# A change to a kernel

A Trainium2 kernel in Tile. Each change is traced through the code before it is run; then its result is given, and at the end why.

## The inputs

From the reference program:

~~~python
D_MODEL = 1024
BATCH = 1
SEQ = 256
DEPTH = 1
PLE_DIM = 256
MLA_HEADS = 8
QK_NOPE_DIM = 64
QK_ROPE_DIM = 32
V_HEAD_DIM = 64
Q_LORA_RANK = 384
KV_LORA_RANK = 256
ROPE_THETA = 10000.0
Q_BLOCK = 128
CONV_CHANNELS = 512
CONV_WIDTH = 31
MLA_WIDTH = MLA_HEADS * V_HEAD_DIM
D_MIX = MLA_WIDTH + CONV_CHANNELS
IN_PROJ_DIM = Q_LORA_RANK + KV_LORA_RANK + QK_ROPE_DIM + 2 * CONV_CHANNELS
D_FF = 2816
FFN_CONV_WIDTH = 3
NORM_EPS = 1e-6
DEPTH_2 = 2
CHUNK = 64
N_META = 16
DIFF_HEADS = 4
DIFF_HEAD_DIM = 64
DIFF_V_DIM = 2 * DIFF_HEAD_DIM
FOX_HEADS = 8
FOX_HEAD_DIM = 64
DIFF_QK_W = DIFF_HEADS * 2 * DIFF_HEAD_DIM
DIFF_V_W = DIFF_HEADS * DIFF_V_DIM
FOX_W = FOX_HEADS * FOX_HEAD_DIM
EVEN_IN_W = 2 * DIFF_QK_W + DIFF_V_W + 3 * FOX_W + FOX_HEADS
EVEN_MIX_W = DIFF_V_W + FOX_W
RET_HEADS = 4
RET_QK_DIM = D_MODEL // RET_HEADS
RET_V_DIM = 2 * RET_QK_DIM
RET_QK_W = RET_HEADS * RET_QK_DIM
RET_V_W = RET_HEADS * RET_V_DIM
RET_IN_W = 2 * RET_QK_W + 2 * RET_V_W
def setup_inputs(seed=0):
    out = dict(first_inputs(seed))
    for name, value in second_inputs(seed + 1).items():
        if name != "x":
            out[name + "_2"] = value
    return out
def setup_inputs(seed=0):
    import zlib
    import numpy as np
    out = dict(_drawn_inputs(seed))
    spreads = {}
    factors = {'g_q_a': 4.571,
     'g_kv_a': 3.035,
     'conv_b': 3.192,
     'conv_ln_b': 17.382,
     'ffn_dw_b': 8.0,
     'g_ple': 3.215,
     'diff_lambda_2': 5.55,
     'diff_subln_g_2': 35.53,
     'conv_ln_g': 2.726}
    for name, (base, spread) in spreads.items():
        noise = np.random.default_rng([zlib.crc32(name.encode()), seed]).standard_normal(out[name].shape)
        drawn = base * np.exp(spread * noise) if base else spread * noise
        out[name] = __import__('jax').numpy.asarray(drawn.astype(out[name].dtype))
    for name, factor in factors.items():
        out[name] = (out[name] * factor).astype(out[name].dtype)
    return out
~~~

## The kernel

This version passes the check below. Parts that the changes do not touch are left out, as marked.

~~~python
import math
from contextlib import ExitStack
import numpy as np
import concourse.bass as bass
import concourse.tile as tile
from concourse import mybir
from concourse._compat import with_exitstack
F32 = mybir.dt.float32
F32R = mybir.dt.float32r
I32 = mybir.dt.int32
AF = mybir.ActivationFunctionType
ALU = mybir.AluOpType
AX = mybir.AxisListType
P = 128
T = 256
NM = 16
T2 = T + NM
TX = T2 + 2
D = 1024
KD = D // P
DFF = 2816
KF1 = DFF // P
KF2 = 4096 // P
UB = 8
NEG = -1.0e30
LOW = 1500
LG = 3
LATE0 = 2
LATE1 = 2
WOL = 3
XL_ = 4
SMB = 5
UB_U = 3
TB_T = 4
TB_E = 3
PT = 17
EVEN_ORDER = (
# ... lines 38 to 40 left out
EVEN_START = {
# ... lines 42 to 46 left out
ALPHA = 4.0 ** 0.25
MLA_SCALE = 96.0 ** -0.5
LAM_INIT = 0.8 - 0.6 * math.exp(0.0)
COLS = [
    ("g_mix_pre", 8), ("g_q_a", 3), ("g_kv_a", 2), ("conv_w", 124), ("conv_b", 4),
    ("conv_ln_g", 4), ("conv_ln_b", 4), ("dw_w", 66), ("dw_b", 22),
    ("ln_g00", 8), ("ln_g01", 8), ("ln_g10", 8), ("ln_b00", 8), ("ln_b01", 8), ("ln_b10", 8),
    ("f_bias", 1), ("inv_freq", 1), ("turn", 1), ("phase", 1), ("sign", 1),
]
OFF = {}
_o = 0
for _n, _c in COLS:
    OFF[_n] = _o
    _o += _c
NCOLS = _o
ROWS = ["g_mix_post", "g_ffn_pre", "g_ffn_post", "g_ple", "ln_g11", "ln_b11"]
class Weights:
    def __init__(self, nc, wall, raw_p, h_p, l_p, ahead=1):
        self.nc, self.wall = nc, wall
        self.raw_p, self.h_p, self.l_p = raw_p, h_p, l_p
        self.ahead = ahead
        self.n_units = wall.shape[0]
        self.loaded = 0
        self.units = {}
        self.pos = 0
    def _load(self):
        nc, u = self.nc, self.loaded
        raw = self.raw_p.tile([P, UB * P], F32, tag="wraw", name="wraw")
        h = self.h_p.tile([P, UB * P], F32R, tag="wh", name="wh")
        lo = self.l_p.tile([P, UB * P], F32R, tag="wl", name="wl")
# ... lines 77 to 86 left out
        self.loaded += 1
    def take(self, n, width=1):
        out = []
        for _ in range(n):
            u, o = divmod(self.pos, UB)
            while self.loaded <= min(u + self.ahead, self.n_units - 1):
                self._load()
            h, lo = self.units[u]
            s = slice(o * P, (o + width) * P)
            out.append((h[:, s], lo[:, s]))
            self.pos += width
            self.units.pop(u - 12, None)
        return out
@with_exitstack
def tile_kernel(ctx: ExitStack, tc: tile.TileContext, A: dict, out: bass.AP, dbg=None, stop=None):
    nc = tc.nc
    PE, ACT, DVE, POOL = nc.tensor, nc.scalar, nc.vector, nc.gpsimd
    const = ctx.enter_context(tc.tile_pool(name="const", bufs=1))
    raw_p = ctx.enter_context(tc.tile_pool(name="raw_p", bufs=4))
    h_p = ctx.enter_context(tc.tile_pool(name="h_p", bufs=5))
    l_p = ctx.enter_context(tc.tile_pool(name="l_p", bufs=5))
    slot = ctx.enter_context(tc.tile_pool(name="slot", bufs=8))
    act1 = ctx.enter_context(tc.tile_pool(name="act1", bufs=1))
    tmp = ctx.enter_context(tc.tile_pool(name="tmp", bufs=4))
    sm_p = ctx.enter_context(tc.tile_pool(name="sm_p", bufs=2))
    tiny = ctx.enter_context(tc.tile_pool(name="tiny", bufs=2))
    psA = ctx.enter_context(tc.tile_pool(name="psA", bufs=3, space=bass.MemoryType.PSUM))
    psS = ctx.enter_context(tc.tile_pool(name="psS", bufs=2, space=bass.MemoryType.PSUM))
    psT = ctx.enter_context(tc.tile_pool(name="psT", bufs=2, space=bass.MemoryType.PSUM))
    psO = ctx.enter_context(tc.tile_pool(name="psO", bufs=1, space=bass.MemoryType.PSUM))
    W = Weights(nc, A["wall"], raw_p, h_p, l_p)
    def S(name, shape=None, dt=F32):
        return slot.tile(shape or [P, 8, T2], dt, tag="S", name=name)
    def Z(name, shape=None, dt=F32):
        return act1.tile(shape or [P, 8, T2], dt, tag="Z", bufs=2, name=name)
    def acc():
        return psA.tile([P, 512], F32, tag="acc", name="acc")
    def ps_s():
        return psS.tile([P, 512], F32, tag="ps", name="ps")
    def ps_t():
        return psT.tile([P, 512], F32, tag="pt", name="pt")
    def ps_o():
        return psO.tile([P, 512], F32, tag="po", name="po")
    def tt(n=T2, tag="t", bufs=TB_T):
        bufs = TB_E if tag == "e" else bufs
        return tmp.tile([P, n], F32, tag=tag, bufs=bufs, name=tag)
    def uu(n=512):
        return tmp.tile([P, n], F32, tag="u", bufs=UB_U, name="u")
    def col(n, name, bufs=2):
        return tiny.tile([P, n], F32, tag=name, bufs=bufs, name=name)
    def sm_t():
        return sm_p.tile([P, 416], F32, tag="sm", bufs=SMB, name="sm")
    def dump(name, ap):
        if dbg is not None and name in dbg:
            nc.sync.dma_start(out=dbg[name], in_=ap)
    active = []
    def start(gen):
        active.append(gen)
    def tick():
        for g in list(active):
            if next(g, "end") == "end":
                active.remove(g)
    def drain():
        while active:
            tick()
    xT = S("xT", [P, KD, T])
    cols = const.tile([P, NCOLS], F32, name="cols")
# ... lines 154 to 156 left out
    ident = const.tile([P, P], F32, name="ident")
# ... lines 158 to 168 left out
    ones = const.tile([P, P], F32, name="ones")
    DVE.memset(ones, 1.0)
    nhalf = const.tile([P, 8], F32, name="nhalf")
    POOL.memset(nhalf, -0.5)
    def C(name, i=0, n=1):
        o = OFF[name] + i
        return cols[:, o:o + n]
    def split(x, h, lo):
        ACT.copy(h, x)
        DVE.tensor_sub(lo, x, h.bitcast(F32))
    def split_g(x, g, h, lo):
        ACT.activation(h, x, AF.Copy, scale=g)
        DVE.scalar_tensor_tensor(lo, x, g, h.bitcast(F32), op0=ALU.mult, op1=ALU.subtract)
    def mm3(o, w, x, start, stop):
        wh, wl = w
        xh, xl = x
        PE.matmul(o, lhsT=wh, rhs=xh, start=start, stop=False)
        PE.matmul(o, lhsT=wh, rhs=xl, start=False, stop=False)
        PE.matmul(o, lhsT=wl, rhs=xh, start=False, stop=stop)
    def mm3x(o, w, x, start, stop):
        wh, wl = w
        xh, xl = x
        PE.matmul(o, lhsT=xh, rhs=wh, start=start, stop=False)
        PE.matmul(o, lhsT=xh, rhs=wl, start=False, stop=False)
        PE.matmul(o, lhsT=xl, rhs=wh, start=False, stop=stop)
    def wstat(n, k, x):
        o = acc()
        for kk in range(k):
            (w,) = W.take(1)
            mm3(o[:, :n], w, x(kk), kk == 0, kk == k - 1)
        return o
    def rpow(dst, src, mul, eps):
        n = src.shape[-1]
        v = col(8, "rpow", 4)[:, :n]
        DVE.tensor_scalar(v, src, mul, eps, op0=ALU.mult, op1=ALU.add)
        POOL.tensor_tensor(dst, v, nhalf[:, :n], ALU.pow)
    def bcast(ps, c, sl, isl=slice(0, P)):
        PE.matmul(ps[:, sl], lhsT=c.to_broadcast([P, P]), rhs=ident[:, isl], start=True, stop=True)
    def bcast256(c2, ps):
        for t in range(2):
            bcast(ps, c2[:, t:t + 1], slice(t * P, (t + 1) * P))
        return ps[:, :T]
    def colsum(ps, ci, src, tiles):
        for i, t0 in enumerate(tiles):
            PE.matmul(ps[:, ci + i:ci + i + 1], lhsT=src[:, t0:t0 + P], rhs=ones[:, 0:1],
                      start=True, stop=True)
    def rows(*names):
        t = S("rows", [P, 2, D])
        for i, n in enumerate(names):
            nc.sync.dma_start(out=t[:, i, :], in_=A["rows"][ROWS.index(n)].partition_broadcast(P))
        return t[:, 0, :], t[:, 1, :]
    def xsteps(k, x, banks, ncols=2):
        for kk in range(k):
            ws = W.take(ncols, 4)
            for t in range(2):
                for c in range(ncols):
                    mm3x(banks[t][c], ws[c], x(kk, t), kk == 0, False)
            yield
    def xlast(k, n, x, banks, ncols=2):
        ws = [W.take(ncols, 4) for _ in range(n)]
        for t in range(2):
            for c in range(ncols):
                for i in range(n):
                    mm3x(banks[t][c], ws[i][c], x(k - n + i, t), k == n and i == 0, i == n - 1)
            yield t
    def token_rstd(srcs, n, eps):
        sq = col(4, "tsq")
        for c, s in enumerate(srcs):
            junk = tmp.tile([P, 512], F32, tag="junk", bufs=1, name="junk")
            ACT.activation(junk, s, AF.Square, accum_out=sq[:, c:c + 1])
        DVE.tensor_add(sq[:, 2:3], sq[:, 0:1], sq[:, 1:2])
        r = col(1, "trs")
        rpow(r, sq[:, 2:3], 1.0 / n, eps)
        return r
    def to_T(src, c, h, lo, s):
        pt = ps_t()
        for i in range(4):
            PE.transpose(pt[:, i * P:(i + 1) * P], src[:, i * P:(i + 1) * P], ident)
        split(pt.rearrange("p (a b) -> p a b", b=P), h[:, 4 * c:4 * c + 4, s], lo[:, 4 * c:4 * c + 4, s])
    low = lambda: tc.high_priority(offset=-LOW)
    XH = act1.tile([P, KD, TX], F32R, tag="XH", name="XH")
    XL = act1.tile([P, KD, TX], F32R, tag="XL", name="XL")
    W._load()
    xtok = Z("xtok", [P, 2, D])
# ... lines 253 to 256 left out
    def xb1(kk):
        return XH[:, kk, :T], XL[:, kk, :T]
    conv = S("conv", [P, 2168])
    cpad = conv[:, 0:1144].rearrange("p (a t) -> p a t", a=4)
    cv = conv[:, 1144:2168].rearrange("p (a t) -> p a t", a=4)
    POOL.memset(cpad[:, :, 0:30], 0.0)
    PADC = 30
    dg = Z("dg", [P, PT, P])
    def conv_dve(j, i0, n, first):
        a = cv[:, j, :]
        w = C("conv_w", j * 31, 31)
        for i in range(i0, i0 + n):
            if first and i == i0:
                DVE.tensor_scalar(a, cpad[:, j, i:i + T], w[:, i:i + 1], C("conv_b", j), op0=ALU.mult, op1=ALU.add)
            else:
                DVE.scalar_tensor_tensor(a, cpad[:, j, i:i + T], w[:, i:i + 1], a, op0=ALU.mult, op1=ALU.add)
            yield
    def conv_pool(j, n):
        a = cv[:, j, :]
        w = C("conv_w", j * 31, 31)
        ACT.activation(a, cpad[:, j, 0:T], AF.Identity, scale=w[:, 0:1], bias=C("conv_b", j))
        for i in range(1, n):
            p = tt(T, "e")
            ACT.activation(p, cpad[:, j, i:i + T], AF.Copy, scale=w[:, i:i + 1])
            POOL.tensor_add(a, a, p)
    def run(*gens):
        gens = list(gens)
        while gens:
            for g in list(gens):
                if next(g, "end") == "end":
                    gens.remove(g)
    ss = col(4, "ss")
    for t in range(2):
        for c in range(2):
            junk = tmp.tile([P, 512], F32, tag="junk", bufs=1, name="junk")
# ... lines 292 to 315 left out
    TWO_PI = 2.0 * math.pi
    c1 = 6.28125
    c2 = float(np.float32(round((TWO_PI - c1) * 2 ** 19) / 2 ** 19))
# ... lines 319 to 326 left out
    DVE.tensor_scalar(n1, n0, 12582912.0, None, op0=ALU.add)
    DVE.tensor_scalar(n1, n1, -12582912.0, None, op0=ALU.add)
    for cc in (c1, c2, c3):
        DVE.scalar_tensor_tensor(ang, n1, -cc, ang, op0=ALU.mult, op1=ALU.add)
    DVE.tensor_scalar(ang, ang, C("phase"), 3.1415925, op0=ALU.add, op1=ALU.min)
    DVE.tensor_scalar(ang, ang, -3.1415925, C("sign"), op0=ALU.max, op1=ALU.mult)
    ACT.activation(trig, ang, AF.Sin)
    trigF = S("trigF", [P, 2, T])
    POOL.memset(trigF, 1.0)
    ACT.copy(trigF[64:128, 0, :], trig[64:128])
    ACT.copy(trigF[0:64, 1, :], trig[0:64])
    trig1 = tt(T)
    DVE.tensor_mul(trig1, trig, rstd1)
    def latent(j, hl, gname, sq):
        pk = wstat(T, KD, xb1)
        split_g(pk[:, :T], C(gname, j), hl[:, 0, j, :], hl[:, 1, j, :])
        if j == 0:
            ACT.activation(sq, pk[:, :T], AF.Square)
        else:
            q = tt(T, "g", 2)
            ACT.activation(q, pk[:, :T], AF.Square)
            DVE.tensor_add(sq, sq, q)
    def latent_rstd(sq, n, name, scale=1.0):
        pst = ps_o()
        colsum(pst, 0, sq, (0, P))
        v = col(2, "lv")
        DVE.tensor_mul(v, pst[:, 0:2], r1sq)
        w = col(2, "lw")
        rpow(w, v, 1.0 / n, 1e-6)
        r = col(2, name)
        DVE.scalar_tensor_tensor(r, w, scale, r1, op0=ALU.mult, op1=ALU.mult)
        return r
# ... lines 359 to 369 left out
    latent(1, qH, "g_q_a", qsq)
    ACT.copy(rkv_bc, bcast256(rkv, ps_s()))
    latent(2, qH, "g_q_a", qsq)
    kT = S("kT", [P, 8, T])
    qT = S("qT", [P, 8, T])
    vt = S("vt", [P, 2, 512])
    psel = ps_s()
    PE.matmul(psel[:, :T], lhsT=sel, rhs=kr, start=True, stop=True)
    kTv = kT.rearrange("p (a b) t -> p a b t", b=2)
    ACT.copy(kTv[64:128, :, 0, :], psel[64:128, :T].unsqueeze(1).to_broadcast([64, 4, T]))
    ACT.copy(kTv[0:64, :, 1, :], psel[0:64, :T].unsqueeze(1).to_broadcast([64, 4, T]))
    for j in range(4):
# ... lines 382 to 386 left out
    for kk in range(2):
# ... lines 388 to 393 left out
    FQ = trigF
# ... lines 395 to 401 left out
    mixH = S("mixH", [P, 8, T], F32R)
    mixL = S("mixL", [P, 8, T], F32R)
    TP = (slice(0, P), slice(P, 3 * P))
    mla_o = {}
    def mla_head(h):
        sc = ps_s()
        PE.matmul(sc[:, 0:P], lhsT=qT[:, h, 0:P], rhs=kT[:, h, 0:P], start=True, stop=True)
        PE.matmul(sc[:, P:3 * P], lhsT=qT[:, h, P:T], rhs=kT[:, h, :], start=True, stop=True)
        sm = sm_t()
        st = col(8, "mst", 4)
        for i, s in enumerate(TP):
            DVE.tensor_tensor_reduce(sm[:, s], sc[:, s], cmask[:, s], 1.0, NEG, op0=ALU.add,
                                     op1=ALU.max, accum_out=st[:, i:i + 1])
        DVE.tensor_scalar(st[:, 2:4], st[:, 0:2], -1.0, None, op0=ALU.mult)
        for i, s in enumerate(TP):
            ACT.activation(sm[:, s], sm[:, s], AF.Exp, bias=st[:, 2 + i:3 + i],
                           accum_out=st[:, 4 + i:5 + i])
        DVE.reciprocal(st[:, 6:8], st[:, 4:6])
        for i, s in enumerate(TP):
            POOL.tensor_scalar(sm[:, s], sm[:, s], st[:, 6 + i:7 + i], None, op0=ALU.mult)
        yield
        yield
        pt = ps_t()
        for i in range(3):
            PE.transpose(pt[:, i * P:(i + 1) * P], sm[:, i * P:(i + 1) * P], ident)
        pts = sm_p.tile([P, 384], F32, tag="pts", bufs=3, name="pts")
        ACT.copy(pts, pt[:, :384])
        yield
        e = h % 2
        if e == 0:
            mla_o[h // 2] = ps_o()
        o = mla_o[h // 2][64 * e:64 * e + 64]
        vs = slice(64 * h, 64 * h + 64)
        PE.matmul(o[:, 0:T], lhsT=vt[:, 0, vs], rhs=pts[:, 0:T], start=True, stop=False)
        PE.matmul(o[:, P:T], lhsT=vt[:, 1, vs], rhs=pts[:, T:384], start=False, stop=True)
        if e:
            split(mla_o[h // 2][:, :T], mixH[:, h // 2, :], mixL[:, h // 2, :])
    for h in range(8):
        ps = wstat(T, 3, lambda kk: (qH[:, 0, kk, :], qH[:, 1, kk, :]))
        DVE.tensor_mul(qT[:, h, :], ps[:, :T], FQ[:, h % 2, :])
        tick()
        start(mla_head(h))
    tick()
    g_post, g_fpre = rows("g_mix_post", "g_ffn_pre")
    banks = [[acc(), acc()], [acc(), None]]
    wo = xsteps(KD - WOL, lambda kk, t: (mixH[:, kk, t * P:(t + 1) * P], mixL[:, kk, t * P:(t + 1) * P]), banks)
    tick()
    tick()
    drain()
    banks[1][1] = ps_o()
    for _ in range(min(4, KD - WOL)):
        next(wo)
    gg = S("gg", [P, D])
    POOL.tensor_mul(gg, g_post, g_fpre)
    xg = S("xg", [P, 2, D])
    for t in range(2):
        POOL.tensor_mul(xg[:, t, :], xtok[:, t, :], g_fpre)
    pT = S("pT", [P, 2, T])
    nc.sync.dma_start(out=pT, in_=A["pT"])
    pHL = S("pHL", [P, 2, 2, T], F32R)
    split(pT, pHL[:, 0], pHL[:, 1])
    csq = S("csq", [P, 4, T])
    cs = tt(T, "rb", 2)
    cq = tt(T, "rb", 2)
    for j in (0, 2, 1, 3):
        ACT.activation(csq[:, j, :], cv[:, j, :], AF.Square)
        if j == 2:
            POOL.tensor_add(cs, cv[:, 0, :], cv[:, 2, :])
            POOL.tensor_add(cq, csq[:, 0, :], csq[:, 2, :])
        elif j:
            DVE.tensor_add(cs, cs, cv[:, j, :])
            DVE.tensor_add(cq, cq, csq[:, j, :])
    pst = ps_t()
    colsum(pst, 0, cs, (0, P))
    colsum(pst, 2, cq, (0, P))
    st = col(16, "cst", 1)
    DVE.tensor_scalar(st[:, 0:4], pst[:, 0:4], 1.0 / 512, None, op0=ALU.mult)
    DVE.tensor_mul(st[:, 4:6], st[:, 0:2], st[:, 0:2])
    DVE.tensor_sub(st[:, 6:8], st[:, 2:4], st[:, 4:6])
    DVE.tensor_scalar(st[:, 6:8], st[:, 6:8], 0.0, 1e-6, op0=ALU.max, op1=ALU.add)
    POOL.tensor_tensor(st[:, 8:10], st[:, 6:8], nhalf[:, 0:2], ALU.pow)
    DVE.tensor_mul(st[:, 10:12], st[:, 0:2], st[:, 8:10])
    rc_bc = tt(T)
    mr_bc = tt(T)
    ACT.copy(rc_bc, bcast256(st[:, 8:10], ps_t()))
    ACT.copy(mr_bc, bcast256(st[:, 10:12], ps_t()))
    for j in range(4):
        DVE.tensor_mul(cv[:, j, :], cv[:, j, :], rc_bc)
        DVE.tensor_sub(cv[:, j, :], cv[:, j, :], mr_bc)
        ACT.activation(cv[:, j, :], cv[:, j, :], AF.Silu, scale=C("conv_ln_g", j), bias=C("conv_ln_b", j))
        split(cv[:, j, :], mixH[:, 4 + j, :], mixL[:, 4 + j, :])
    dump("mixH", mixH.bitcast(F32))
    dump("mixL", mixL.bitcast(F32))
    for _ in wo:
        pass
    e_t = S("e", [P, 2, D])
    h1 = Z("h1", [P, 2, D])
    r2 = col(2, "r2")
    def ple(t, ps):
        s = slice(t * P, (t + 1) * P)
        for kk in range(2):
            for c in range(2):
                mm3x(ps[c], wple[2 * kk + c], (pHL[:, 0, kk, s], pHL[:, 1, kk, s]), kk == 0, kk == 1)
    wple, ple_ps = None, []
    for t in xlast(KD, WOL, lambda kk, t: (mixH[:, kk, t * P:(t + 1) * P], mixL[:, kk, t * P:(t + 1) * P]), banks):
        r = token_rstd(banks[t], D, 1e-6)
        hgs = []
        for c in range(2):
            s = slice(512 * c, 512 * c + 512)
            hg = uu()
            DVE.scalar_tensor_tensor(hg, banks[t][c], r, gg[:, s], op0=ALU.mult, op1=ALU.mult)
            DVE.tensor_add(hg, hg, xg[:, t, s])
            hgs.append(hg)
        for c in range(2):
            s = slice(512 * c, 512 * c + 512)
            DVE.scalar_tensor_tensor(h1[:, t, s], banks[t][c], r, g_post[:, s], op0=ALU.mult, op1=ALU.mult)
            POOL.tensor_add(h1[:, t, s], h1[:, t, s], xtok[:, t, s])
        if t == 1:
            wple = W.take(4, 4)
            ple_ps.append([ps_s(), ps_s()])
            ple(0, ple_ps[0])
        for c in range(2):
            to_T(hgs[c], c, XH, XL, slice(t * P, (t + 1) * P))
        sq = col(4, "hsq")
        for c in range(2):
            junk = tmp.tile([P, 512], F32, tag="junk", bufs=1, name="junk")
            ACT.activation(junk, h1[:, t, 512 * c:512 * c + 512], AF.Square, accum_out=sq[:, c:c + 1])
        DVE.tensor_add(sq[:, 2:3], sq[:, 0:1], sq[:, 1:2])
        rpow(r2[:, t:t + 1], sq[:, 2:3], 1.0 / D, 1e-6)
    ple_ps.append([acc(), acc()])
    ple(1, ple_ps[1])
    dump("h1", h1)
    g_ple, g_fpost = rows("g_ple", "g_ffn_post")
    r2_bc = act1.tile([P, T2], F32, tag="mu", name="r2_bc")[:, :T]
    hid = []
# ... lines 537 to 540 left out
        ACT.activation(y, gs, AF.Identity, scale=C("dw_w", 3 * m + 2), bias=C("dw_b", m))
# ... lines 542 to 549 left out
    for m in range(KF1):
# ... lines 551 to 557 left out
        if m == 1:
            for t in range(2):
                r = token_rstd(ple_ps[t], D, 1e-6)
                for c in range(2):
                    s = slice(512 * c, 512 * c + 512)
                    DVE.scalar_tensor_tensor(e_t[:, t, s], ple_ps[t][c], r, g_ple[:, s], op0=ALU.mult, op1=ALU.mult)
            dump("e", e_t)
    def xhid(kk, t):
        s = slice(t * P, (t + 1) * P)
        return hid[kk // 4][:, 0, kk % 4, s], hid[kk // 4][:, 1, kk % 4, s]
    banks = [[acc(), acc()], [acc(), ps_o()]]
    for _ in xsteps(KF1 - XL_, xhid, banks):
        pass
    h2 = Z("h2", [P, 2, D])
    GH = S("GH", [P, KD, T], F32R)
    GL = S("GL", [P, KD, T], F32R)
    meta = const.tile([P, KD, NM], F32, name="meta")
# ... lines 575 to 577 left out
    def h2_part(t):
        r = token_rstd(banks[t], D, 1e-6)
        for c in range(2):
            s = slice(512 * c, 512 * c + 512)
            DVE.scalar_tensor_tensor(h2[:, t, s], banks[t][c], r, g_fpost[:, s], op0=ALU.mult, op1=ALU.mult)
            DVE.tensor_add(h2[:, t, s], h2[:, t, s], h1[:, t, s])
    def h2_T(t):
        for c in range(2):
            to_T(h2[:, t, 512 * c:512 * c + 512], c, GH, GL, slice(t * P, (t + 1) * P))
# ... lines 587 to 616 left out
    def xb2(kk):
        return XH[:, kk, :T2], XL[:, kk, :T2]
# ... lines 619 to 631 left out
    mixH = S("mixH", [P, 8, T2], F32R)
    mixL = S("mixL", [P, 8, T2], F32R)
    hp = Z("hp", [P, KD, T2])
    g08 = const.tile([P, P], F32, name="g08")
    lam = const.tile([P, 1], F32, name="lam")
    R0, R1 = slice(NM, NM + P), slice(NM + P, T2)
    PARTS = (slice(0, 144), slice(144, 416))
    MP = (slice(0, NM),)
    def lam_prep():
        DVE.tensor_scalar(g08, tab[:, 1664:1792], 1.0 - LAM_INIT, None, op0=ALU.mult)
        lp = tt(P)
        lv = tab[:, 1792:2048].rearrange("p (a b d) -> p a b d", a=2, b=2)
        DVE.tensor_mul(lp.rearrange("p (a d) -> p a d", a=2), lv[:, :, 0, :], lv[:, :, 1, :])
        ls = col(4, "ls", 1)
        DVE.reduce_sum(ls[:, 0:2], lp.rearrange("p (a d) -> p a d", a=2), axis=AX.X)
        ACT.activation(ls[:, 2:4], ls[:, 0:2], AF.Exp)
        DVE.tensor_scalar(lam, ls[:, 2:3], ls[:, 3:4], LAM_INIT, op0=ALU.subtract, op1=ALU.add)
    def to_V(vT, dst01, dstm):
        pt = ps_t()
        PE.transpose(pt[:, 0:P], vT[:, R0], ident)
        PE.transpose(pt[:, P:2 * P], vT[:, R1], ident)
        PE.transpose(pt[0:NM, 2 * P:3 * P], vT[:, 0:NM], ident)
        dst01(pt[:, 0:2 * P].rearrange("p (a b) -> p a b", a=2))
        DVE.tensor_copy(dstm, pt[0:NM, 2 * P:3 * P])
    def scores(sc, q, k):
        PE.matmul(sc[:, 0:144], lhsT=q[:, R0], rhs=k[:, 0:144], start=True, stop=True)
        PE.matmul(sc[:, 144:416], lhsT=q[:, R1], rhs=k[:, 0:T2], start=True, stop=True)
    def softmax_exp(sc, bias, parts, st, i0):
        n = len(parts)
        sm = sm_t()
        for i, s in enumerate(parts):
            DVE.tensor_tensor_reduce(sm[:, s], sc[:, s], bias[i], 1.0, NEG, op0=ALU.add, op1=ALU.max,
                                     accum_out=st[:, i0 + i:i0 + i + 1])
        DVE.tensor_scalar(st[:, i0 + 4:i0 + 4 + n], st[:, i0:i0 + n], -1.0, None, op0=ALU.mult)
        for i, s in enumerate(parts):
            ACT.activation(sm[:, s], sm[:, s], AF.Exp, bias=st[:, i0 + 4 + i:i0 + 5 + i],
                           accum_out=st[:, i0 + 8 + i:i0 + 9 + i])
        DVE.reciprocal(st[:, i0 + 12:i0 + 12 + n], st[:, i0 + 8:i0 + 8 + n])
        return sm
    def st16():
        return col(16, "st", 6)
    def ptm_t():
        return sm_p.tile([NM, 512], F32, tag="ptm", bufs=2, name="ptm")
    def p_T(pd, ptm_ps):
        pt = ps_t()
        PE.transpose(pt[:, 0:P], pd[:, 16:144], ident)
        PE.transpose(pt[:, P:2 * P], pd[:, 160:288], ident)
        PE.transpose(pt[:, 2 * P:3 * P], pd[:, 288:416], ident)
        PE.transpose(ptm_ps[0:NM, 0:P], pd[:, 0:16], ident)
        PE.transpose(ptm_ps[0:NM, P:2 * P], pd[:, 144:160], ident)
        pts = sm_p.tile([P, 384], F32, tag="pts", bufs=3, name="pts")
        ACT.copy(pts, pt[:, :384])
        return pts
    def dbias(h):
        b = tab[:, h * T2:(h + 1) * T2]
        return (b[:, P:T2], b)
    def diff_head(h):
        st = [st16(), st16()]
        sms = []
# ... lines 691 to 703 left out
        pm_ = ps_s()
        pts = p_T(sm0, pm_)
# ... lines 706 to 716 left out
        jk = tmp.tile([P, 512], F32, tag="junk", bufs=1, name="junk")
# ... lines 718 to 726 left out
        pt = ps_t()
        for i in range(2):
            PE.transpose(pt[:, i * P:(i + 1) * P], os_[:, i * P:(i + 1) * P], ident)
        split(pt[:, :T], mixH[:, h, NM:T2], mixL[:, h, NM:T2])
    def meta_T(pd):
        pt = ps_t()
        PE.transpose(pt[0:NM, 0:P], pd[:, 0:NM], ident)
        ptm = ptm_t()
        ACT.copy(ptm[:, 0:P], pt[0:NM, 0:P])
        return ptm
    def diff_meta():
        st = [st16(), st16()]
        sms = []
# ... lines 740 to 759 left out
        jk = tmp.tile([P, 512], F32, tag="junk", bufs=1, name="junk")
# ... lines 761 to 766 left out
        pt = ps_t()
# ... lines 768 to 770 left out
    def fox_pair(j):
        sms = []
        for e in range(2):
            st = st16()
            sc = ps_s()
            h = 2 * j + e
            scores(sc, qf[0:66, h, :], kf[0:66, h, :])
            sm = softmax_exp(sc, (fmask[:, P:T2], fmask), PARTS, st, 0)
            for i, s in enumerate(PARTS):
                POOL.tensor_scalar(sm[:, s], sm[:, s], st[:, 12 + i:13 + i], None, op0=ALU.mult)
            sms.append(sm)
        yield
        yield
        pm_ = ps_s()
        pts = [p_T(sms[e], pm_[:, e * 256:(e + 1) * 256]) for e in range(2)]
        ptm = ptm_t()
        ACT.copy(ptm, pm_[0:NM, :])
        yield
        po = ps_o()
        for e in range(2):
# ... lines 791 to 797 left out
        st = st16()
# ... lines 799 to 803 left out
        sm = softmax_exp(sc, (fmeta,), MP, st, 0)
# ... lines 805 to 818 left out
    def v_flush():
        while vT_prev:
            j, vT = vT_prev.pop()
            s = slice(j * P, (j + 1) * P)
            to_V(vT, lambda v: ACT.copy(V01[:, :, s], v), Vm[0:NM, s])
    def v_block(j):
        ps = wstat(T2, KD, xb2)
        v_flush()
        vT = tt(T2, "g", 2)
        ACT.copy(vT, ps[:, :T2])
        vT_prev.append((j, vT))
    def forget():
        ps = wstat(T2, KD, xb2)
        fx = tt(T2)[0:8]
        ACT.activation(fx, ps[0:8, :T2], AF.Identity, bias=C("f_bias")[0:8])
        fa = tt(T2)[0:8]
        DVE.scalar_tensor_tensor(fa, fx, -1.0, fx, op0=ALU.mult, op1=ALU.max)
        ACT.activation(fa, fa, AF.Exp, scale=-1.0)
        ACT.activation(fa, fa, AF.Ln, bias=ones[0:8, 0:1])
        DVE.scalar_tensor_tensor(fx, fx, 0.0, fa, op0=ALU.min, op1=ALU.subtract)
        return fx
    def forget_cum(lf):
        pt = ps_t()
# ... lines 842 to 856 left out
    def dq_block(h):
        ps = wstat(T2, KD, xb2)
        ACT.mul(dqk[:, 0, h, :], ps[:, :T2], 0.125)
    def dk_block(h):
        ps = wstat(T2, KD, xb2)
        DVE.tensor_copy(dqk[:, 1, h, :], ps[:, :T2])
    def fq_block(j):
        ps = wstat(T2, KD, xb2)
        ACT.mul(qf[0:64, 2 * j, :], ps[0:64, :T2], 0.125)
        ACT.mul(qf[0:64, 2 * j + 1, :], ps[64:128, :T2], 0.125)
    def fk_block(j):
        ps = wstat(T2, KD, xb2)
        DVE.tensor_copy(kf[0:64, 2 * j, :], ps[0:64, :T2])
        DVE.tensor_copy(kf[0:64, 2 * j + 1, :], ps[64:128, :T2])
# ... lines 871 to 875 left out
        elif kind in ("dv", "fv"):
# ... lines 877 to 902 left out
    class LN:
        def __init__(self, g, b, lo, eps=1e-5):
            self.g, self.b, self.lo = g, b, lo
            self.n = T2 - lo
            self.z = Z("z", [P, KD, T2])
            self.s = act1.tile([P, T2], F32, tag="lns", name="lns")
            self.q = act1.tile([P, T2], F32, tag="lnq", name="lnq")
            self.pend = []
            self.step = 0
# ... lines 912 to 943 left out
        def spread(self):
            lo, st = self.lo, self.st
            tiles = (NM, NM + P) if lo else (0, P, T2 - P)
            self.mu = act1.tile([P, T2], F32, tag="mu", name="mu")
            self.rs = act1.tile([P, T2], F32, tag="rs", name="rs")
# ... lines 949 to 957 left out
        def residual(self):
            if not self.res:
                return
            k = self.res.pop(0)
            v = self.z[:, k, self.lo:T2]
            POOL.tensor_sub(v, v, self.mu[:, self.lo:T2])
            POOL.tensor_mul(v, v, self.rs[:, self.lo:T2])
            ACT.activation(hp[:, k, self.lo:T2], v, AF.Identity, scale=C(self.g, k), bias=C(self.b, k))
# ... lines 966 to 971 left out
            def evac():
                gb = col(2, "gbc", 3)
                ACT.copy(gb, ps[:, n:n + 2])
                u = tt(T2, "e")[:, :n]
                DVE.scalar_tensor_tensor(u, self.mu[:, lo:T2], gb[:, 0:1], ps[:, :n], op0=ALU.mult, op1=ALU.add)
                DVE.tensor_mul(u, u, self.rs[:, lo:T2])
                fin(u, gb[:, 1:2])
# ... lines 979 to 989 left out
    def wstat_late(k, late, x, n, each):
        ps = [acc() for _ in range(LG)]
        for a, b in ((0, k - late), (k - late, k)):
            for m in range(LG):
                for kk in range(a, b):
                    (w,) = W.take(1)
                    mm3(ps[m][:, :n], w, x(kk), kk == 0, kk == k - 1)
                if a:
                    each(m, ps[m])
        for m in range(LG, KD):
            each(m, wstat(n, k, x))
    def ffn1(ln, lo):
        n = T2 - lo
        hid = []
        for m in range(KF2):
            if m % 4 == 0:
                hid.append(S("hid", [P, 2, 4, n], F32R))
            def fin(r, b, m=m):
                ACT.activation(r, r, AF.Relu, bias=b)
                ACT.activation(r, r, AF.Square)
                split(r, hid[m // 4][:, 0, m % 4, :], hid[m // 4][:, 1, m % 4, :])
            ln.product(lo, fin)
        return hid
# ... lines 1013 to 1022 left out
    RV = [S("rv", [P, D * 2]), S("rv", [P, D * 2])]
    RVm = S("rvm", [P, D * 2])
    for m in range(8):
        ln.product(NM, lambda u, b, m=m: ACT.activation(rq_t[:, m, :], u, AF.Identity, bias=b))
# ... lines 1027 to 1034 left out
        st = sm_t()
# ... lines 1036 to 1053 left out
        st, stm = ret_s[h]
# ... lines 1055 to 1075 left out
        rb = tt(T2, "rb", 2)[:, :T]
# ... lines 1077 to 1079 left out
    def rv_flush():
        while rv_pend:
            m, vT = rv_pend.pop(0)
            s = slice(m * P, (m + 1) * P)
            def both(v):
                ACT.copy(RV[0][:, s], v[:, 0])
                DVE.tensor_copy(RV[1][:, s], v[:, 1])
            to_V(vT, both, RVm[0:NM, s])
    def rv_fin(m, u, b):
        vT = tt(T2, "g", 2)
        ACT.activation(vT, u, AF.Identity, bias=b)
        rv_pend.append((m, vT))
    def rg_fin(h, v, u, b):
        ot, rb = ret_o[h]
        ACT.activation(u, u, AF.Silu, bias=b)
        on = tt(T2, "os", 2)[:, :T]
        DVE.tensor_mul(on, ot[:, v, :], rb)
        DVE.tensor_mul(on, on, u)
        split(on, yHL[h][:, 0, v, :], yHL[h][:, 1, v, :])
    RET_START = {4: 0, 9: 1, 13: 2, 18: 3}
# ... lines 1100 to 1115 left out
        ln.product(NM, lambda u, b, h=h, v=v: rg_fin(h, v, u, b))
# ... lines 1117 to 1132 left out
    gr = Z("gr", [P, 2, D])
    for i, n in enumerate(("ln_g11", "ln_b11")):
        nc.sync.dma_start(out=gr[:, i, :], in_=A["rows"][ROWS.index(n)].partition_broadcast(P))
    banks = [[acc(), acc()], [acc(), ps_o()]]
    for _ in xsteps(KF2 - XL_, xhid, banks):
        pass
    for t in xlast(KF2, XL_, xhid, banks):
        bs = col(12, "bs").rearrange("p (a b) -> p a b", a=2)
        for c in range(2):
# ... lines 1142 to 1158 left out
def _blk(w):
    k, m = w.shape
    return w.reshape(k // P, P, m // P, P)
def _wstat(w):
    return _blk(w).transpose(2, 0, 1, 3).reshape(-1, P, P)
def _xstat(w):
    return _blk(w).transpose(0, 2, 1, 3).reshape(-1, P, P)
def _late(w, late):
    b = _blk(w).transpose(2, 0, 1, 3)
    k = b.shape[1] - late
    return np.concatenate([b[:LG, :k].reshape(-1, P, P), b[:LG, k:].reshape(-1, P, P), b[LG:].reshape(-1, P, P)])
def _fm(v):
    return np.ascontiguousarray(v.reshape(-1, P).T)
def host(i):
# ... lines 1173 to 1190 left out
    gu = np.stack([gate.reshape(KF1, KD, P, P), up.reshape(KF1, KD, P, P)], 1).reshape(-1, P, P)
# ... lines 1192 to 1195 left out
            for k, h in EVEN_ORDER]
    parts = [
        _wstat(np.concatenate(first, 1)), _wstat(kb), _xstat(vb), _wstat(np.concatenate(qb, 1)),
        _xstat(i["w_o"][0]), _xstat(i["w_ple_proj"][0]), gu, _xstat(i["w_ffn_down"][0]),
        _xstat(plg[:, :512]), _xstat(plg[:, 512:]),
        _wstat(np.concatenate(even, 1)), _late(i["even_w_out_2"][0], LATE0),
        _wstat(i["ffn_w1_2"][0]), _wstat(i["ffn_w2_2"][0]),
# ... lines 1203 to 1215 left out
    ln_g, ln_b = i["ln_g_2"], i["ln_b_2"]
    fb = np.zeros((P, 1), np.float32)
    fb[:8, 0] = i["even_f_bias_2"][0]
    vals = {
        "g_mix_pre": _fm(i["g_mix_pre"][0]), "g_q_a": _fm(i["g_q_a"][0]), "g_kv_a": _fm(i["g_kv_a"][0]),
        "conv_w": i["conv_w"][0].reshape(31, 4, P).transpose(2, 1, 0).reshape(P, 124),
        "conv_b": _fm(i["conv_b"][0]), "conv_ln_g": _fm(i["conv_ln_g"][0]), "conv_ln_b": _fm(i["conv_ln_b"][0]),
        "dw_w": i["ffn_dw_w"][0].reshape(3, KF1, P).transpose(2, 1, 0).reshape(P, 66),
        "dw_b": _fm(i["ffn_dw_b"][0]),
        "ln_g00": _fm(ln_g[0, 0]), "ln_g01": _fm(ln_g[0, 1]), "ln_g10": _fm(ln_g[1, 0]),
# ... lines 1226 to 1229 left out
        "sign": np.where(is_sin & (r < 16), -1.0, 1.0).astype(np.float32)[:, None],
    }
    cols = np.concatenate([vals[n] for n, _ in COLS], 1)
    rows = np.stack([i["g_mix_post"][0], i["g_ffn_pre"][0], i["g_ffn_post"][0], i["g_ple"][0], ln_g[1, 1], ln_b[1, 1]])
    tri = np.where(np.arange(P)[None, :] <= np.arange(P)[:, None], 0.0, NEG).astype(np.float32)
    cmask = np.concatenate([tri, np.zeros((P, P), np.float32), tri], 1)
    q = 144 + np.arange(P)[:, None]
    kk = np.arange(T2)[None, :]
# ... lines 1238 to 1271 left out
def kernel(**inputs):
# ... lines 1273 to 1278 left out
    for name, a in arrs.items():
        feed[f"in_{name}_dram"] = a
        A[name] = nc.dram_tensor(f"in_{name}_dram", a.shape, mybir.dt.from_np(a.dtype), kind="ExternalInput").ap()
    out = nc.dram_tensor("out_0_dram", (T, D), F32, kind="ExternalOutput").ap()
# ... lines 1283 to 1287 left out
~~~

## The check

Each version is built for the chip and then run in the instruction-level simulator with its race detector on. The run must end, and the outputs must be finite and agree with the reference within bounds. A version can fail by a data race, a semaphore race, a deadlock, NaN or inf, wrong values, a read of memory that it has not written, or a refusal by the build. The simulator fills memory that was never written with NaN and refuses most reads of bytes that still belong to an earlier tile. Tile gives a tile its slot at its first write; tiles of one tag take their slots in the order in which the code first writes them, while other ready work may be reordered; a deadlock over slots is found when the kernel is built.

## Change 1, to the kernel above

~~~diff
--- before.py
+++ after.py
@@ -29,8 +29,14 @@
 LATE1 = 2
 WOL = 3
 XL_ = 4
-SMB = 5
-UB_U = 3
+SMB = 4
+WO_ORDER = [4, 5, 6, 7, 0, 1, 2, 3]
+WO_SKIP = 0
+CLN = {5: (0, 2), 6: (1,), 7: (3,)}
+NA = 4
+NT = 1
+DIA = 3
+UB_U = 2
 TB_T = 4
 TB_E = 3
 PT = 17
@@ -48,7 +54,7 @@
 MLA_SCALE = 96.0 ** -0.5
 LAM_INIT = 0.8 - 0.6 * math.exp(0.0)
 COLS = [
-    ("g_mix_pre", 8), ("g_q_a", 3), ("g_kv_a", 2), ("conv_w", 124), ("conv_b", 4),
+    ("g_mix_pre", 8), ("g_ffn_pre", 8), ("g_q_a", 3), ("g_kv_a", 2), ("conv_w", 124), ("conv_b", 4),
     ("conv_ln_g", 4), ("conv_ln_b", 4), ("dw_w", 66), ("dw_b", 22),
     ("ln_g00", 8), ("ln_g01", 8), ("ln_g10", 8), ("ln_b00", 8), ("ln_b01", 8), ("ln_b10", 8),
     ("f_bias", 1), ("inv_freq", 1), ("turn", 1), ("phase", 1), ("sign", 1),
@@ -59,7 +65,7 @@
     OFF[_n] = _o
     _o += _c
 NCOLS = _o
-ROWS = ["g_mix_post", "g_ffn_pre", "g_ffn_post", "g_ple", "ln_g11", "ln_b11"]
+ROWS = ["g_mix_post", "g_ffn_post", "g_ple", "ln_g11", "ln_b11"]
 class Weights:
     def __init__(self, nc, wall, raw_p, h_p, l_p, ahead=1):
         self.nc, self.wall = nc, wall
@@ -110,9 +116,9 @@
     tmp = ctx.enter_context(tc.tile_pool(name="tmp", bufs=4))
     sm_p = ctx.enter_context(tc.tile_pool(name="sm_p", bufs=2))
     tiny = ctx.enter_context(tc.tile_pool(name="tiny", bufs=2))
-    psA = ctx.enter_context(tc.tile_pool(name="psA", bufs=3, space=bass.MemoryType.PSUM))
+    psA = ctx.enter_context(tc.tile_pool(name="psA", bufs=NA, space=bass.MemoryType.PSUM))
     psS = ctx.enter_context(tc.tile_pool(name="psS", bufs=2, space=bass.MemoryType.PSUM))
-    psT = ctx.enter_context(tc.tile_pool(name="psT", bufs=2, space=bass.MemoryType.PSUM))
+    psT = ctx.enter_context(tc.tile_pool(name="psT", bufs=NT, space=bass.MemoryType.PSUM))
     psO = ctx.enter_context(tc.tile_pool(name="psO", bufs=1, space=bass.MemoryType.PSUM))
     W = Weights(nc, A["wall"], raw_p, h_p, l_p)
     def S(name, shape=None, dt=F32):
@@ -240,11 +246,22 @@
         r = col(1, "trs")
         rpow(r, sq[:, 2:3], 1.0 / n, eps)
         return r
-    def to_T(src, c, h, lo, s):
+    def diag2(c2):
+        d = tmp.tile([P, 2, P], F32, tag="dia", bufs=DIA, name="dia")
+        for i in range(2):
+            ACT.activation(d[:, i, :], ident, AF.Copy, scale=c2[:, i:i + 1])
+        return d
+    def scaled_T(o, src, dia):
+        PE.matmul(o, lhsT=src, rhs=dia, start=True, stop=True)
+    def to_T(src, c, h, lo, s, g=None):
         pt = ps_t()
         for i in range(4):
             PE.transpose(pt[:, i * P:(i + 1) * P], src[:, i * P:(i + 1) * P], ident)
-        split(pt.rearrange("p (a b) -> p a b", b=P), h[:, 4 * c:4 * c + 4, s], lo[:, 4 * c:4 * c + 4, s])
+        if g is None:
+            split(pt.rearrange("p (a b) -> p a b", b=P), h[:, 4 * c:4 * c + 4, s], lo[:, 4 * c:4 * c + 4, s])
+        else:
+            for i in range(4):
+                split_g(pt[:, i * P:(i + 1) * P], C(g, 4 * c + i), h[:, 4 * c + i, s], lo[:, 4 * c + i, s])
     low = lambda: tc.high_priority(offset=-LOW)
     XH = act1.tile([P, KD, TX], F32R, tag="XH", name="XH")
     XL = act1.tile([P, KD, TX], F32R, tag="XL", name="XL")
@@ -331,7 +348,9 @@
     DVE.tensor_scalar(ang, ang, C("phase"), 3.1415925, op0=ALU.add, op1=ALU.min)
     DVE.tensor_scalar(ang, ang, -3.1415925, C("sign"), op0=ALU.max, op1=ALU.mult)
     ACT.activation(trig, ang, AF.Sin)
-    trigF = S("trigF", [P, 2, T])
+    tfv = S("tfv", [P, 1536])
+    trigF = tfv[:, 0:512].rearrange("p (a t) -> p a t", a=2)
+    vt = tfv[:, 512:1536].rearrange("p (a t) -> p a t", a=2)
     POOL.memset(trigF, 1.0)
     ACT.copy(trigF[64:128, 0, :], trig[64:128])
     ACT.copy(trigF[0:64, 1, :], trig[0:64])
@@ -372,7 +391,6 @@
     latent(2, qH, "g_q_a", qsq)
     kT = S("kT", [P, 8, T])
     qT = S("qT", [P, 8, T])
-    vt = S("vt", [P, 2, 512])
     psel = ps_s()
     PE.matmul(psel[:, :T], lhsT=sel, rhs=kr, start=True, stop=True)
     kTv = kT.rearrange("p (a b) t -> p a b t", b=2)
@@ -417,13 +435,12 @@
             ACT.activation(sm[:, s], sm[:, s], AF.Exp, bias=st[:, 2 + i:3 + i],
                            accum_out=st[:, 4 + i:5 + i])
         DVE.reciprocal(st[:, 6:8], st[:, 4:6])
-        for i, s in enumerate(TP):
-            POOL.tensor_scalar(sm[:, s], sm[:, s], st[:, 6 + i:7 + i], None, op0=ALU.mult)
+        dia = diag2(st[:, 6:8])
         yield
         yield
         pt = ps_t()
         for i in range(3):
-            PE.transpose(pt[:, i * P:(i + 1) * P], sm[:, i * P:(i + 1) * P], ident)
+            scaled_T(pt[:, i * P:(i + 1) * P], sm[:, i * P:(i + 1) * P], dia[:, min(i, 1), :])
         pts = sm_p.tile([P, 384], F32, tag="pts", bufs=3, name="pts")
         ACT.copy(pts, pt[:, :384])
         yield
@@ -436,100 +453,104 @@
         PE.matmul(o[:, P:T], lhsT=vt[:, 1, vs], rhs=pts[:, T:384], start=False, stop=True)
         if e:
             split(mla_o[h // 2][:, :T], mixH[:, h // 2, :], mixL[:, h // 2, :])
+    cst = col(32, "cst", 1)
+    def conv_sums(j):
+        q = tt(T)
+        ACT.activation(q, cv[:, j, :], AF.Square)
+        pst = ps_t()
+        colsum(pst, 0, cv[:, j, :], (0, P))
+        colsum(pst, 2, q, (0, P))
+        DVE.tensor_copy(cst[:, 16 + 4 * j:20 + 4 * j], pst[:, 0:4])
+    def conv_norm():
+        st = cst
+        DVE.reduce_sum(st[:, 0:4], st[:, 16:32].rearrange("p (j a) -> p a j", a=4), axis=AX.X)
+        DVE.tensor_scalar(st[:, 0:4], st[:, 0:4], 1.0 / 512, None, op0=ALU.mult)
+        DVE.tensor_mul(st[:, 4:6], st[:, 0:2], st[:, 0:2])
+        DVE.tensor_sub(st[:, 6:8], st[:, 2:4], st[:, 4:6])
+        DVE.tensor_scalar(st[:, 6:8], st[:, 6:8], 0.0, 1e-6, op0=ALU.max, op1=ALU.add)
+        POOL.tensor_tensor(st[:, 8:10], st[:, 6:8], nhalf[:, 0:2], ALU.pow)
+        DVE.tensor_mul(st[:, 10:12], st[:, 0:2], st[:, 8:10])
+        yield
+        pb = ps_t()
+        for i in range(2):
+            for t in range(2):
+                bcast(pb, st[:, 8 + 2 * i + t:9 + 2 * i + t], slice(i * T + t * P, i * T + t * P + P))
+        rc = uu()
+        ACT.copy(rc, pb)
+        for j in range(4):
+            DVE.tensor_mul(cv[:, j, :], cv[:, j, :], rc[:, 0:T])
+            DVE.tensor_sub(cv[:, j, :], cv[:, j, :], rc[:, T:2 * T])
+            ACT.activation(cv[:, j, :], cv[:, j, :], AF.Silu, scale=C("conv_ln_g", j), bias=C("conv_ln_b", j))
+            split(cv[:, j, :], mixH[:, 4 + j, :], mixL[:, 4 + j, :])
+            if j % 2:
+                yield
+    def conv_ln(h):
+        for j in CLN.get(h, ()):
+            conv_sums(j)
+        if h == max(CLN):
+            start(conv_norm())
     for h in range(8):
         ps = wstat(T, 3, lambda kk: (qH[:, 0, kk, :], qH[:, 1, kk, :]))
         DVE.tensor_mul(qT[:, h, :], ps[:, :T], FQ[:, h % 2, :])
         tick()
         start(mla_head(h))
-    tick()
-    g_post, g_fpre = rows("g_mix_post", "g_ffn_pre")
-    banks = [[acc(), acc()], [acc(), None]]
-    wo = xsteps(KD - WOL, lambda kk, t: (mixH[:, kk, t * P:(t + 1) * P], mixL[:, kk, t * P:(t + 1) * P]), banks)
-    tick()
-    tick()
-    drain()
-    banks[1][1] = ps_o()
-    for _ in range(min(4, KD - WOL)):
-        next(wo)
-    gg = S("gg", [P, D])
-    POOL.tensor_mul(gg, g_post, g_fpre)
-    xg = S("xg", [P, 2, D])
-    for t in range(2):
-        POOL.tensor_mul(xg[:, t, :], xtok[:, t, :], g_fpre)
-    pT = S("pT", [P, 2, T])
+        conv_ln(h)
+    g_post, _ = rows("g_mix_post")
+    banks = [[acc(), acc()], [acc(), acc()]]
+    def xmix(kk, t):
+        k = WO_ORDER[kk]
+        return mixH[:, k, t * P:(t + 1) * P], mixL[:, k, t * P:(t + 1) * P]
+    wo = xsteps(KD - WOL, xmix, banks)
+    h = 8
+    while active or h <= max(CLN):
+        tick()
+        conv_ln(h)
+        if h - 8 >= WO_SKIP:
+            next(wo, None)
+        h += 1
+    pT = uu().rearrange("p (a t) -> p a t", a=2)
     nc.sync.dma_start(out=pT, in_=A["pT"])
     pHL = S("pHL", [P, 2, 2, T], F32R)
     split(pT, pHL[:, 0], pHL[:, 1])
-    csq = S("csq", [P, 4, T])
-    cs = tt(T, "rb", 2)
-    cq = tt(T, "rb", 2)
-    for j in (0, 2, 1, 3):
-        ACT.activation(csq[:, j, :], cv[:, j, :], AF.Square)
-        if j == 2:
-            POOL.tensor_add(cs, cv[:, 0, :], cv[:, 2, :])
-            POOL.tensor_add(cq, csq[:, 0, :], csq[:, 2, :])
-        elif j:
-            DVE.tensor_add(cs, cs, cv[:, j, :])
-            DVE.tensor_add(cq, cq, csq[:, j, :])
-    pst = ps_t()
-    colsum(pst, 0, cs, (0, P))
-    colsum(pst, 2, cq, (0, P))
-    st = col(16, "cst", 1)
-    DVE.tensor_scalar(st[:, 0:4], pst[:, 0:4], 1.0 / 512, None, op0=ALU.mult)
-    DVE.tensor_mul(st[:, 4:6], st[:, 0:2], st[:, 0:2])
-    DVE.tensor_sub(st[:, 6:8], st[:, 2:4], st[:, 4:6])
-    DVE.tensor_scalar(st[:, 6:8], st[:, 6:8], 0.0, 1e-6, op0=ALU.max, op1=ALU.add)
-    POOL.tensor_tensor(st[:, 8:10], st[:, 6:8], nhalf[:, 0:2], ALU.pow)
-    DVE.tensor_mul(st[:, 10:12], st[:, 0:2], st[:, 8:10])
-    rc_bc = tt(T)
-    mr_bc = tt(T)
-    ACT.copy(rc_bc, bcast256(st[:, 8:10], ps_t()))
-    ACT.copy(mr_bc, bcast256(st[:, 10:12], ps_t()))
-    for j in range(4):
-        DVE.tensor_mul(cv[:, j, :], cv[:, j, :], rc_bc)
-        DVE.tensor_sub(cv[:, j, :], cv[:, j, :], mr_bc)
-        ACT.activation(cv[:, j, :], cv[:, j, :], AF.Silu, scale=C("conv_ln_g", j), bias=C("conv_ln_b", j))
-        split(cv[:, j, :], mixH[:, 4 + j, :], mixL[:, 4 + j, :])
-    dump("mixH", mixH.bitcast(F32))
-    dump("mixL", mixL.bitcast(F32))
     for _ in wo:
         pass
     e_t = S("e", [P, 2, D])
     h1 = Z("h1", [P, 2, D])
     r2 = col(2, "r2")
+    ple_ps = []
     def ple(t, ps):
         s = slice(t * P, (t + 1) * P)
         for kk in range(2):
             for c in range(2):
                 mm3x(ps[c], wple[2 * kk + c], (pHL[:, 0, kk, s], pHL[:, 1, kk, s]), kk == 0, kk == 1)
-    wple, ple_ps = None, []
-    for t in xlast(KD, WOL, lambda kk, t: (mixH[:, kk, t * P:(t + 1) * P], mixL[:, kk, t * P:(t + 1) * P]), banks):
+    def h1_part(t):
         r = token_rstd(banks[t], D, 1e-6)
-        hgs = []
-        for c in range(2):
-            s = slice(512 * c, 512 * c + 512)
-            hg = uu()
-            DVE.scalar_tensor_tensor(hg, banks[t][c], r, gg[:, s], op0=ALU.mult, op1=ALU.mult)
-            DVE.tensor_add(hg, hg, xg[:, t, s])
-            hgs.append(hg)
         for c in range(2):
             s = slice(512 * c, 512 * c + 512)
             DVE.scalar_tensor_tensor(h1[:, t, s], banks[t][c], r, g_post[:, s], op0=ALU.mult, op1=ALU.mult)
-            POOL.tensor_add(h1[:, t, s], h1[:, t, s], xtok[:, t, s])
-        if t == 1:
-            wple = W.take(4, 4)
-            ple_ps.append([ps_s(), ps_s()])
-            ple(0, ple_ps[0])
+            DVE.tensor_add(h1[:, t, s], h1[:, t, s], xtok[:, t, s])
+    def h1_T(t):
         for c in range(2):
-            to_T(hgs[c], c, XH, XL, slice(t * P, (t + 1) * P))
+            to_T(h1[:, t, 512 * c:512 * c + 512], c, XH, XL, slice(t * P, (t + 1) * P), "g_ffn_pre")
+    def h1_rms(t):
         sq = col(4, "hsq")
         for c in range(2):
             junk = tmp.tile([P, 512], F32, tag="junk", bufs=1, name="junk")
             ACT.activation(junk, h1[:, t, 512 * c:512 * c + 512], AF.Square, accum_out=sq[:, c:c + 1])
         DVE.tensor_add(sq[:, 2:3], sq[:, 0:1], sq[:, 1:2])
         rpow(r2[:, t:t + 1], sq[:, 2:3], 1.0 / D, 1e-6)
+    for t in xlast(KD, WOL, xmix, banks):
+        if t == 1:
+            wple = W.take(4, 4)
+            ple_ps.append([ps_s(), ps_s()])
+            ple(0, ple_ps[0])
+            h1_T(0)
+        h1_part(t)
     ple_ps.append([acc(), acc()])
     ple(1, ple_ps[1])
+    h1_T(1)
+    h1_rms(0)
+    h1_rms(1)
     dump("h1", h1)
     g_ple, g_fpost = rows("g_ple", "g_ffn_post")
     r2_bc = act1.tile([P, T2], F32, tag="mu", name="r2_bc")[:, :T]
@@ -565,7 +586,7 @@
     def xhid(kk, t):
         s = slice(t * P, (t + 1) * P)
         return hid[kk // 4][:, 0, kk % 4, s], hid[kk // 4][:, 1, kk % 4, s]
-    banks = [[acc(), acc()], [acc(), ps_o()]]
+    banks = [[acc(), acc()], [acc(), acc()]]
     for _ in xsteps(KF1 - XL_, xhid, banks):
         pass
     h2 = Z("h2", [P, 2, D])
@@ -672,13 +693,14 @@
         return col(16, "st", 6)
     def ptm_t():
         return sm_p.tile([NM, 512], F32, tag="ptm", bufs=2, name="ptm")
-    def p_T(pd, ptm_ps):
+    def p_T(pd, ptm_ps, tr=None):
         pt = ps_t()
-        PE.transpose(pt[:, 0:P], pd[:, 16:144], ident)
-        PE.transpose(pt[:, P:2 * P], pd[:, 160:288], ident)
-        PE.transpose(pt[:, 2 * P:3 * P], pd[:, 288:416], ident)
-        PE.transpose(ptm_ps[0:NM, 0:P], pd[:, 0:16], ident)
-        PE.transpose(ptm_ps[0:NM, P:2 * P], pd[:, 144:160], ident)
+        tr = tr or (lambda o, src, i: PE.transpose(o, src, ident))
+        tr(pt[:, 0:P], pd[:, 16:144], 0)
+        tr(pt[:, P:2 * P], pd[:, 160:288], 1)
+        tr(pt[:, 2 * P:3 * P], pd[:, 288:416], 1)
+        tr(ptm_ps[0:NM, 0:P], pd[:, 0:16], 0)
+        tr(ptm_ps[0:NM, P:2 * P], pd[:, 144:160], 1)
         pts = sm_p.tile([P, 384], F32, tag="pts", bufs=3, name="pts")
         ACT.copy(pts, pt[:, :384])
         return pts
@@ -776,13 +798,12 @@
             h = 2 * j + e
             scores(sc, qf[0:66, h, :], kf[0:66, h, :])
             sm = softmax_exp(sc, (fmask[:, P:T2], fmask), PARTS, st, 0)
-            for i, s in enumerate(PARTS):
-                POOL.tensor_scalar(sm[:, s], sm[:, s], st[:, 12 + i:13 + i], None, op0=ALU.mult)
-            sms.append(sm)
+            sms.append((sm, diag2(st[:, 12:14])))
         yield
         yield
         pm_ = ps_s()
-        pts = [p_T(sms[e], pm_[:, e * 256:(e + 1) * 256]) for e in range(2)]
+        pts = [p_T(sm, pm_[:, e * 256:(e + 1) * 256], lambda o, src, i: scaled_T(o, src, dia[:, i, :]))
+               for e, (sm, dia) in enumerate(sms)]
         ptm = ptm_t()
         ACT.copy(ptm, pm_[0:NM, :])
         yield
@@ -1133,7 +1154,7 @@
     gr = Z("gr", [P, 2, D])
     for i, n in enumerate(("ln_g11", "ln_b11")):
         nc.sync.dma_start(out=gr[:, i, :], in_=A["rows"][ROWS.index(n)].partition_broadcast(P))
-    banks = [[acc(), acc()], [acc(), ps_o()]]
+    banks = [[acc(), acc()], [acc(), acc()]]
     for _ in xsteps(KF2 - XL_, xhid, banks):
         pass
     for t in xlast(KF2, XL_, xhid, banks):
@@ -1196,7 +1217,7 @@
             for k, h in EVEN_ORDER]
     parts = [
         _wstat(np.concatenate(first, 1)), _wstat(kb), _xstat(vb), _wstat(np.concatenate(qb, 1)),
-        _xstat(i["w_o"][0]), _xstat(i["w_ple_proj"][0]), gu, _xstat(i["w_ffn_down"][0]),
+        _xstat(i["w_o"][0].reshape(KD, P, D)[WO_ORDER].reshape(D, D)), _xstat(i["w_ple_proj"][0]), gu, _xstat(i["w_ffn_down"][0]),
         _xstat(plg[:, :512]), _xstat(plg[:, 512:]),
         _wstat(np.concatenate(even, 1)), _late(i["even_w_out_2"][0], LATE0),
         _wstat(i["ffn_w1_2"][0]), _wstat(i["ffn_w2_2"][0]),
@@ -1217,7 +1238,7 @@
     fb = np.zeros((P, 1), np.float32)
     fb[:8, 0] = i["even_f_bias_2"][0]
     vals = {
-        "g_mix_pre": _fm(i["g_mix_pre"][0]), "g_q_a": _fm(i["g_q_a"][0]), "g_kv_a": _fm(i["g_kv_a"][0]),
+        "g_mix_pre": _fm(i["g_mix_pre"][0]), "g_ffn_pre": _fm(i["g_ffn_pre"][0]), "g_q_a": _fm(i["g_q_a"][0]), "g_kv_a": _fm(i["g_kv_a"][0]),
         "conv_w": i["conv_w"][0].reshape(31, 4, P).transpose(2, 1, 0).reshape(P, 124),
         "conv_b": _fm(i["conv_b"][0]), "conv_ln_g": _fm(i["conv_ln_g"][0]), "conv_ln_b": _fm(i["conv_ln_b"][0]),
         "dw_w": i["ffn_dw_w"][0].reshape(3, KF1, P).transpose(2, 1, 0).reshape(P, 66),
@@ -1230,7 +1251,7 @@
         "sign": np.where(is_sin & (r < 16), -1.0, 1.0).astype(np.float32)[:, None],
     }
     cols = np.concatenate([vals[n] for n, _ in COLS], 1)
-    rows = np.stack([i["g_mix_post"][0], i["g_ffn_pre"][0], i["g_ffn_post"][0], i["g_ple"][0], ln_g[1, 1], ln_b[1, 1]])
+    rows = np.stack([i["g_mix_post"][0], i["g_ffn_post"][0], i["g_ple"][0], ln_g[1, 1], ln_b[1, 1]])
     tri = np.where(np.arange(P)[None, :] <= np.arange(P)[:, None], 0.0, NEG).astype(np.float32)
     cmask = np.concatenate([tri, np.zeros((P, P), np.float32), tri], 1)
     q = 144 + np.arange(P)[:, None]
~~~

### Trace

1. The hunks, in order.
- Constants: SMB 5 to 4, UB_U 3 to 2, new `WO_ORDER`, `WO_SKIP = 0`, `CLN`, `NA`, `NT`, `DIA`.
- `g_ffn_pre` moves from `ROWS` to `COLS`, on device and in host.
- PSUM: psA 3 to 4 banks, psT 2 to 1.
- New `diag2`, `scaled_T`; `to_T` gains `g`.
- `trigF` and `vt` become views of one S tile, `tfv`.
- `mla_head` and `fox_pair`: normalisation moves from POOL into a diagonal matmul; `p_T` gains `tr`.
- Conv LayerNorm becomes `conv_sums` and the generator `conv_norm`, run among the heads; the output projection is interleaved by `xsteps` over `xmix`.
- `h1`: the gain `g_ffn_pre` is applied at the transpose; `gg`, `xg`, `csq` go; `pT` becomes a `u` tile.
- Three bank lists use `acc()` in place of `ps_o()`.
- Host: the rows of `w_o` are permuted by `WO_ORDER`.

2. PSUM capacity. Tiles are [P, 512] F32, one 2 KiB bank each: 4 + 2 + 1 + 1 = 8 banks, and the Trainium skill's PSUM page gives 8. It fits exactly.

3. SBUF. `dia` adds 3 × 1024 = 3072 bytes per partition, `cst` 64, `cols` 32: 3168 in all. The `u` tag saves 2048 and `sm` saves 1664: 3712. The total shrinks by 544. `tfv` has 1536 × 4 = 6144 bytes, below the 8 × 272 × 4 = 8704 of an S slot. Closed.

4. Does the diagonal product give the right transpose? `PE.matmul(o, lhsT=src, rhs=dia` gives o[k, q] = sum over p of src[p, k] · dia[p, q] = src[q, k] · r[q]. In `mla_head`, `dia[:, min(i, 1), :]` uses reciprocal 0 for block 0 and reciprocal 1 for blocks 1 and 2; `TP` splits the columns at P, so this agrees. In `fox_pair`, st[:, 12:14] is written by the reciprocal with i0 = 0 and n = 2, and the indices 0, 1, 1, 0, 1 match `PARTS`. The lambda is called inside its own comprehension trip, so `dia` is the right one. ACT with a [P, 1] scale is the form `split_g` already has. All legal.

5. Slots of `sm` and `dia` in the MLA loop. Head h starts at trip h, runs its scores at trip h+1, idles at h+2, transposes at h+3 and multiplies by V at h+4. `tick` goes oldest first, so at most three `sm` and `dia` are alive at once. Four and three suffice. For fox pairs the start table is left out, so the overlap there stays undetermined.

6. `conv_sums` reads cv[:, 0], cv[:, 2] at trip 5, cv[:, 1] at 6, cv[:, 3] at 7. The code that issues the conv taps is left out, so whether cv is complete by then cannot be settled. Into `cst`, columns 16:32 are filled by j = 0..3 before `conv_norm` reduces over them, since trip 7 calls `conv_sums(3)` and then `start(conv_norm())`.

7. Who writes `mixH[:, 4..7, :]`, and when in the code? Only `split(cv[:, j, :], mixH[:, 4 + j, :], mixL[:, 4 + j, :])` inside `conv_norm`; the heads write `mixH[:, h // 2, :]`, indices 0 to 3. The generator is appended at the end of trip 7, after that trip's `tick()`. Its first resume is therefore the first tick of the `while` loop.

8. The `while` loop, first trip, h = 8. `tick()` resumes the old heads and then `conv_norm`. It goes from `DVE.reduce_sum` to `DVE.tensor_mul(st[:, 10:12], ...)` and stops at the first `yield`. No broadcast, no Silu and no split has been emitted. `conv_ln(8)` finds no key and 8 is not max(CLN) = 7. Then `if h - 8 >= WO_SKIP` is 0 >= 0, true, and `next(wo, None)` runs.

9. What does that first `next(wo)` emit? `xsteps` starts its body at kk = 0: `W.take(2, 4)`, then for t and c `mm3x(banks[t][c], ws[c], x(kk, t), kk == 0, False)`, and only then yields. `xmix(0, t)` picks k = WO_ORDER[0] = 4, so the operands are `mixH[:, 4, t * P:(t + 1) * P]` and the same slice of `mixL`. These matmuls are traced before the only write to those bytes.

10. Could Tile's dependency tracking repair it? It takes reads and writes in traced order, so the later split on index 4 becomes a write after this read and waits for it. The matmul has no producer for index 4. The tiles do own their slots, since the split of heads 0 and 1 wrote index 0 earlier, so nothing delays the read for the missing bytes.

11. Second trip, h = 9: `tick()` resumes `conv_norm` through j = 0 and j = 1 and stops at `if j % 2: yield`; indices 4 and 5 are now written. `next(wo)` takes kk = 1, k = 5: written. Third trip, h = 10: j = 2 and 3 are written, kk = 2 reads k = 6: written. Later, kk = 3 reads 7, and kk = 4 (emitted after the heads finish or in a later trip) reads index 0. Only kk = 0 is a trip too early, and it happens on every schedule.

12. What lies in `mixH[:, 4, :]`? The tile is fresh in a reused or untouched S slot, and no instruction of this tile has written index 4. The bytes are either NaN from never being written or an earlier S tile's leftovers. Both are reads of bytes that this tile has not written.

13. Remaining places. `rows("g_mix_post")` leaves half 1 unwritten, and `_` is never read. `h1_T(0)` follows `h1_part(0)` in the code, because `xlast` yields t = 0 first. The permuted `w_o` matches `xmix`, and `xlast` uses kk = 5..7, k = 1, 2, 3, which are head results emitted before. `wple` is assigned before `ple(0, ...)` is called.

14. Weighing. The certain fault is the kk = 0 matmul over `mixH[:, 4]` and `mixL[:, 4]`, traced one tick before `conv_norm` writes them. The undetermined points (fox overlap in `dia`, cv completion) are only possible. If the read were let through, NaN or wrong sums would come next, but the read itself comes first. The forecast is a refused read of unwritten or foreign bytes.

Verdict before the run: it reads memory that it has not written, or goes out of bounds (chance of passing: 4 in 100).

### Result

The version read memory that it had not written, or went out of bounds.

~~~text
RuntimeError: Attempt to read data for sbuf tensor mixH_1021 (id: 164) accessed memory that's potentially conflicting with
  - xT_94 (line 125, id: 6)
~~~

## Trying a fix

Steps 8 to 10 found this fault. The message's mixH_1021 is the tile read at index 4 before its split, and xT_94 (line 125) is the earlier owner of those slot bytes. `WO_SKIP = 0` sets it off; the first `next(wo)` must follow the tick that splits indices 4 and 5.

~~~diff
--- before.py
+++ after.py
@@ -32,5 +32,5 @@
 SMB = 4
 WO_ORDER = [4, 5, 6, 7, 0, 1, 2, 3]
-WO_SKIP = 0
+WO_SKIP = 1
 CLN = {5: (0, 2), 6: (1,), 7: (3,)}
 NA = 4
~~~

At h = 9 the tick writes indices 4 and 5 before kk = 0 reads 4; at h = 10 index 5 is read, at h = 11 index 6. The heads end at h = 11, so `for _ in wo` emits kk = 3 and 4, over 7 and 0. The weight order and the tile counts stay as they were. The hidden risks are the left-out conv taps, which `conv_sums` may read too early, and the fox overlap in `dia`; the build already passed. Chance of passing: 87 in 100.

The patched version passed the check.

The run confirms that delaying `xsteps` by one tick is enough for the check; the patched version was not run on a chip. The patch cures the fault. It gives up the output projection's block at h = 8, so kk = 3 joins kk = 4 after the loop. A `WO_ORDER` that begins with index 0, written by the heads in trip 5, would be another place to mend; no run tried it.

## Why change 1 failed

The deciding rule is Tile's dependency tracking: it orders a read after writes already traced, and here the write is traced later, so it waits for the read instead.

In the kernel before the change, `xsteps` took indices 0 to 3 after `drain()`, and index 4 only after the conv splits.

A chip would be harmed by the code's order: stale bytes would enter the `w_o` sums with nothing to correct them (not run).

The trace in hindsight. The forecast was right: steps 8 and 9 decided it, and they hold. Step 12 left two cases open, NaN or leftovers; the message settles leftovers. Steps 5 and 6 rested their doubts on left-out lines: the overlap of fox pairs in `dia`, and whether `cv` was complete. The patched version keeps both `DIA = 3` and the trips of `CLN`, and it passes, so in the simulator neither is a fault. No second fault was named as certain, and none showed.

To carry over. When a matmul generator is interleaved with a generator that produces its operands, count ticks by hand: for every k block, in the order in which the blocks are used, the split that writes it must be traced before the `next` that reads it.
